# A change to a kernel

A Trainium2 kernel in Tile. Each change is traced through the code before it is run; then its result is given, and at the end why.

## The inputs

From the reference program:

~~~python
D_MODEL = 1024
BATCH = 1
SEQ = 512
DEPTH = 1
CHUNK = 64
N_META = 16
Q_BLOCK = 128
HEAD_DIM = 64
ROPE_DIM = HEAD_DIM // 4
ROPE_THETA = 500000.0
SB_HEADS = 8
DSA_HEADS = 8
KV_LATENT = 128
NOPE_DIM = HEAD_DIM - ROPE_DIM
IDX_HEADS = 8
IDX_DIM = 64
TOPK_MAX = 256
N_GROUPS = 4
EXP_PER_GROUP = 8
N_EXPERTS = N_GROUPS * EXP_PER_GROUP
TOP_E = 2
D_EXPERT = 512
EXPERT_BLOCK = 128
NORM_EPS = 1e-6
SB_W = SB_HEADS * HEAD_DIM
DSA_W = DSA_HEADS * HEAD_DIM
SPLITS = (SB_W, SB_W, SB_W, DSA_W, KV_LATENT, ROPE_DIM, IDX_HEADS * IDX_DIM, IDX_DIM, IDX_HEADS, D_MODEL, D_MODEL)
IN_WIDTH = 3 * SB_W + DSA_W + KV_LATENT + ROPE_DIM + IDX_HEADS * IDX_DIM + IDX_DIM + IDX_HEADS + 2 * D_MODEL
kernel_name = "hybrid_sb_dsa_hmoe_meta"
_drawn_inputs = setup_inputs
def setup_inputs(seed: int = 0) -> dict:
    key = jax.random.key(seed)
    ks = jax.random.split(key, 20)
    f32 = jnp.float32
    nrm = lambda k, shape, s: jax.random.normal(k, shape, f32) * s
    return {
        "x": nrm(ks[0], (BATCH, SEQ, D_MODEL), 1.0),
        "meta_tokens": nrm(ks[1], (N_META, D_MODEL), 1.0),
        "norm_mix_g": 1.0 + nrm(ks[2], (DEPTH, D_MODEL), 0.02),
        "w_in": nrm(ks[3], (DEPTH, D_MODEL, IN_WIDTH), D_MODEL ** -0.5),
        "w_uk": nrm(ks[4], (DEPTH, DSA_HEADS, KV_LATENT, NOPE_DIM), KV_LATENT ** -0.5),
        "w_uv": nrm(ks[5], (DEPTH, DSA_HEADS, KV_LATENT, HEAD_DIM), KV_LATENT ** -0.5),
        "w_up_a": nrm(ks[6], (DEPTH, SB_W, D_MODEL), SB_W ** -0.5),
        "w_up_b": nrm(ks[7], (DEPTH, DSA_W, D_MODEL), DSA_W ** -0.5),
        "w_o": nrm(ks[8], (DEPTH, D_MODEL, D_MODEL), D_MODEL ** -0.5),
        "norm_ffn_g": 1.0 + nrm(ks[9], (DEPTH, D_MODEL), 0.02),
        "w_group": nrm(ks[10], (DEPTH, D_MODEL, N_GROUPS), D_MODEL ** -0.5),
        "b_group": nrm(ks[11], (DEPTH, N_GROUPS), 0.01),
        "w_router": nrm(ks[12], (DEPTH, D_MODEL, N_EXPERTS), D_MODEL ** -0.5),
        "b_router": nrm(ks[13], (DEPTH, N_EXPERTS), 0.01),
        "w1": nrm(ks[14], (DEPTH, N_EXPERTS, D_MODEL, D_EXPERT), D_MODEL ** -0.5),
        "w3": nrm(ks[15], (DEPTH, N_EXPERTS, D_MODEL, D_EXPERT), D_MODEL ** -0.5),
        "w2": nrm(ks[16], (DEPTH, N_EXPERTS, D_EXPERT, D_MODEL), D_EXPERT ** -0.5),
        "norm_final_g": 1.0 + nrm(ks[17], (D_MODEL,), 0.02),
    }
def setup_inputs(seed=0):
    import zlib
    import numpy as np
    out = dict(_drawn_inputs(seed))
    spreads = {}
    factors = {'b_group': 3.206, 'b_router': 3.251, 'norm_final_g': 2.873}
    for name, (base, spread) in spreads.items():
        noise = np.random.default_rng([zlib.crc32(name.encode()), seed]).standard_normal(out[name].shape)
        drawn = base * np.exp(spread * noise) if base else spread * noise
        out[name] = __import__('jax').numpy.asarray(drawn.astype(out[name].dtype))
    for name, factor in factors.items():
        out[name] = (out[name] * factor).astype(out[name].dtype)
    return out
~~~

## The kernel

This version passes the check below. Parts that the changes do not touch are left out, as marked.

~~~python
from contextlib import ExitStack
import numpy as np
import concourse.bass as bass
import concourse.tile as tile
from concourse import mybir
from concourse._compat import with_exitstack
F32 = mybir.dt.float32
F32R = mybir.dt.float32r
F16 = mybir.dt.float16
BF16 = mybir.dt.bfloat16
I32 = mybir.dt.int32
U32 = mybir.dt.uint32
AF = mybir.ActivationFunctionType
ALU = mybir.AluOpType
AX = mybir.AxisListType
D = 1024
T = 512
NM = 16
NK = T + NM
NB = 4
NHEAD = 8
HD = 64
NE = 32
DE = 512
EPS = 1e-6
NEG = -1e30
SLOT = 4224
CAP = 64
MAX_OV = 16
O_QA, O_KA, O_VA, O_QB, O_CKV, O_QI, O_KI, O_GA, O_GB = 0, 512, 1024, 1536, 2048, 2192, 2704, 2776, 3800
C_ID, C_I128, C_COS, C_SIN, C_TOK, C_THR, C_TOKB, C_ONCE = 0, 128, 256, 296, 336, 344, 352, 360
C_MASK, C_ROPE, C_N = 360, 488, 616
# ... lines 33 to 40 left out
    half = 8
# ... lines 42 to 54 left out
def halves(n):
    return [(0, n)] if n <= 512 else [(0, n // 2), (n // 2, n)]
LATE = 2
GATES_A = [4, 4, 4, 4]
TOPK = [(3,), (2,), (1, 0), ()]
class Body:
    def __init__(self, ctx, tc, aps):
# ... lines 62 to 64 left out
        self.cp = ent(tc.tile_pool(name="cp", bufs=1))
        self.big = ent(tc.tile_pool(name="big", bufs=1))
        self.sm = ent(tc.tile_pool(name="sm", bufs=2))
        self.ps = ent(tc.tile_pool(name="ps", bufs=1, space=bass.MemoryType.PSUM))
        self.dr = ent(tc.tile_pool(name="dr", bufs=1, space=bass.MemoryType.DRAM))
# ... lines 70 to 77 left out
    def nm(self, s):
        self.n += 1
        return f"{s}{self.n}"
    def R(self, shape, dt=F32, s="r"):
        return self.big.tile(shape, dt, name=self.nm(s), tag="R", bufs=self.NR)
    def W(self, shape, dt=F32R, s="w"):
        return self.big.tile(shape, dt, name=self.nm(s), tag="W", bufs=self.NW)
    def P(self, shape, dt=F32, s="p"):
        return self.big.tile(shape, dt, name=self.nm(s), tag="P", bufs=self.NP)
    def A(self, shape, dt=F32, s="a"):
        return self.big.tile(shape, dt, name=self.nm(s), tag="A", bufs=self.NA)
    def H(self, shape, dt=F32, s="h"):
        return self.big.tile(shape, dt, name=self.nm(s), tag="H", bufs=self.NH)
    NR, NW, NP, NA, NH = 24, 11, 5, 4, 8
    def mm(self):
        return self.ps.tile([128, 512], F32, name=self.nm("mm"), tag="mm", bufs=5)
    def tr(self):
        return self.ps.tile([128, 512], F32, name=self.nm("tr"), tag="tr", bufs=2)
    def av(self):
        return self.ps.tile([128, 512], F32, name=self.nm("av"), tag="av", bufs=1)
    def S(self, shape, dt=F32, s="s", bufs=2, tag=None):
        return self.sm.tile(shape, dt, name=self.nm(s), tag=tag or s, bufs=bufs)
    def C(self, shape, dt=F32, s="c"):
        return self.cp.tile(shape, dt, name=self.nm(s), tag=self.nm(s), bufs=1)
    def queue(self, shape, *pieces, how=None, tile=None):
        self.loads.append((shape, pieces, tile or self.R))
        self.how.append(how or {})
    def run_ahead(self, n=None):
        want = min(len(self.loads), self.taken + (self.ahead if n is None else n))
        while len(self.issued) < want:
            shape, pieces, tile = self.loads[len(self.issued)]
            t = tile(shape, F32, "raw")
            for dst, src in pieces:
                self.nc.sync.dma_start(dst(t), src)
            self.issued.append(t)
    def take(self):
        self.run_ahead(max(self.ahead, 1))
        t = self.issued[self.taken]
        self.issued[self.taken] = None
        self.taken += 1
        self.run_ahead()
        return t
    def one(self):
        return self.pull(1)[0]
    def pull(self, k):
        while len(self.pre) < k + self.la and self.taken < len(self.loads):
            how = self.how[self.taken]
            raw = self.take()
            self.pre.append(raw if how == "raw" else self.split(raw, **how))
        r, self.pre = self.pre[:k], self.pre[k:]
        return r
    def split(self, raw, n=None, eng=None):
        nc = self.nc
        hi, lo = [self.W([128] + list(raw.shape[1:])) for _ in range(2)]
        r, h, l = (raw, hi, lo) if n is None else [t[:, :, :n] for t in (raw, hi, lo)]
        nc.scalar.activation(h, r, AF.Copy)
        (eng or nc.vector).tensor_tensor(l, r, h.bitcast(F32), ALU.subtract)
        return hi, lo
    def pair_split(self, hi, lo, src, scale=None):
        if scale is None:
            self.nc.scalar.activation(hi, src, AF.Copy)
            return self.nc.vector.tensor_tensor(lo, src, hi.bitcast(F32), ALU.subtract)
        else:
            self.nc.scalar.activation(hi, src, AF.Copy, scale=scale)
            self.nc.vector.scalar_tensor_tensor(lo, src, scale, hi.bitcast(F32), op0=ALU.mult, op1=ALU.subtract)
    def setup(self):
# ... lines 144 to 148 left out
        self.idt = cs[:, C_ID:C_ID + 128]
# ... lines 150 to 159 left out
        self.nhalf = self.C([128, 1], F32, "nhalf")
        nc.gpsimd.memset(self.nhalf, -0.5)
        self.gat = [self.dr.tile([128, 8, 512], F32, name=f"gate{i}", tag=f"gate{i}") for i in range(2)]
        self.u2d = self.dr.tile([T, D], F32, name="u2d", tag="u2d")
        win = a["w_in"].rearrange("(c p) n -> p c n", p=128)
        def unit(*cols, eng=None):
            for kh in range(2):
                pc, at = [], 0
                for c0, n in cols:
                    pc.append((lambda t, at=at, n=n: t[:, :, at:at + n],
                               win[:, 4 * kh:4 * kh + 4, c0:c0 + n]))
                    at += n
                self.queue([128, 4, 256], *pc, how=dict(n=at) if at < 256 else dict(eng=eng))
        def unit128(c0):
            self.queue([128, 8, 128], (lambda t: t, win[:, :, c0:c0 + 128]), how=dict(eng=nc.gpsimd) if c0 >= O_GA else None)
# ... lines 175 to 182 left out
        n = 0
        def gates(k):
            nonlocal n
            for i in range(n, n + k):
                unit128((O_GA if i < 8 else O_GB) + 128 * (i % 8))
            n += k
        def ups(w):
            v = a[w].rearrange("(c p) n -> p c n", p=128)
            for nh in range(2):
                for kp in range(2):
                    self.queue([128, 2, 512], (lambda t: t, v[:, 2 * kp:2 * kp + 2, 512 * nh:512 * nh + 512]))
                yield
        for g in range(4):
# ... lines 196 to 198 left out
            else:
                unit((O_QB, 256))
                unit((O_QB + 256, 256))
            gates(GATES_A[g])
        ua = ups("w_up_a")
        for g in range(4):
            if g < 2:
                next(ua)
        ub = ups("w_up_b")
        next(ub)
        next(ub)
        v = a["w_o"].rearrange("(c p) n -> p c n", p=128)
        for c in range(8):
            self.queue([128, 1, 1024], (lambda t: t, v[:, c:c + 1, :]))
        self.expert_at = len(self.loads)
        pcs = [self.expert_pieces(a["w1"][e], a["w3"][e], a["w2"][e]) for e in self.experts()]
        order = []
        for e in range(NE):
            last = iter(pcs[e - 1][8:] if e > 0 else [])
            for g, c in enumerate(self.spread(e)):
                order += pcs[e][2 * g:2 * g + 2]
                order += [next(last) for _ in range(c)]
        order += pcs[NE - 1][8:]
        for i, (shape, src) in enumerate(order):
            self.queue(shape, (lambda t: t, src), tile=self.home(i))
    def home(self, i):
        first = "R" * 12 + "P" * 4 + "RRWRRWWWWRRWWRRPWW"
        if i < len(first):
            k = first[i]
        else:
            ring = first.replace("P", "")
            k = ring[(i - len(first)) % len(ring)]
        return {"R": self.R, "P": self.P, "W": self.wraw}[k]
    def wraw(self, shape, dt, s):
        return self.W(shape, dt, s)
    def experts(self):
        return [i // 2 + 16 * (i % 2) for i in range(NE)]
    def spread(self, e):
        return [0] * 4 if e == 0 else [0, 1, 1, 2]
    def expert_pieces(self, w1, w3, w2):
        v1, v3 = [w.rearrange("(p c) f -> p c f", p=128) for w in (w1, w3)]
        r = [([128, 2, 512], v[:, 2 * g:2 * g + 2, :]) for g in range(4) for v in (v1, v3)]
        v = w2.rearrange("(p c) f -> p c f", p=128)
        return r + [([128, 1, 1024], v[:, g:g + 1, :]) for g in range(4)]
    def rstd(self, x, rows=128):
        nc = self.nc
        junk = self.A([128, D], F32, "junk")
        ss = self.S([128, 1], F32, "ss")
        nc.scalar.activation(junk[:rows], x, AF.Square, accum_out=ss[:rows])
        ms = self.S([128, 1], F32, "ms")
        nc.vector.tensor_scalar(ms[:rows], ss[:rows], 1.0 / D, EPS, op0=ALU.mult, op1=ALU.add)
        rs = self.S([128, 1], F32, "rs")
        nc.gpsimd.tensor_tensor(rs[:rows], ms[:rows], self.nhalf[:rows], ALU.pow)
        return rs
    def warm(self):
        nc = self.nc
        z = self.H([128, 512], BF16, "zero")
        nc.vector.memset(z, 0.0)
        p = self.mm()
        for i in range(10):
            nc.tensor.matmul(p, z[:, 0:128], z, start=True, stop=True)
# ... lines 260 to 265 left out
        xs = []
# ... lines 267 to 302 left out
    def ust(self, c, b):
        if b < NB:
            cols = slice(NM + 128 * b, NM + 128 * b + 128)
            return self.uH[c // 2][:, c % 2, cols], self.uL[c // 2][:, c % 2, cols]
        return self.umH[:, c, :], self.umL[:, c, :]
    def proj_nat(self, blocks, n, evac):
        nc = self.nc
        w = self.pull(2)
        for i, b in enumerate(blocks):
# ... lines 312 to 319 left out
            evac(b, o)
    def proj_t(self, evac, keys=False):
        nc = self.nc
        hi, lo = self.pull(1)[0]
# ... lines 324 to 344 left out
    def cossin(self, b0, nb):
        r = []
        for c in (C_COS, C_SIN):
            r.append(self.cs[:, c + 8 * b0:c + 8 * (b0 + nb)].rearrange("p (b f) -> p b f", b=nb))
        return r
# ... lines 350 to 354 left out
        def evac(b, p):
            nc.scalar.activation(cn[:, b, :] if b < NB else cm[:, 0, :], p, AF.Copy)
# ... lines 357 to 392 left out
    def nat_q(self):
# ... lines 394 to 404 left out
        return t
    def q_pair_from_nat(self, t, g, scale):
        p = self.tr()
        for b in range(4):
            self.nc.tensor.transpose(p[:, 128 * b:128 * b + 128], t[b // 2][:, b % 2, 128 * g:128 * g + 128], self.idt)
        return self.q_pair(p, scale)
    def q_pair(self, p, scale):
        q = self.P([128, 2, 512], F32R, "Q")
        nc = self.nc
        for i, (s, d) in enumerate(((slice(0, 64), slice(64, 128)), (slice(64, 128), slice(0, 64)))):
            nc.scalar.activation(q[s, i], p[s], AF.Copy, scale=scale)
            nc.vector.scalar_tensor_tensor(q[d, i], p[s], scale, q[s, i].bitcast(F32), op0=ALU.mult, op1=ALU.subtract)
        return q
    def logits(self, q, i, j, hl, diag=False):
        nc = self.nc
        r = []
# ... lines 421 to 431 left out
    OFF = [0, 144, 416, 816]
    def stage_scores(self):
        nc = self.nc
        self.sc = self.cp.tile([128, 1344], F32, name="score", tag="score", bufs=1)
# ... lines 436 to 472 left out
    def v_tiles(self):
        v = [self.R([128, 8, 128], F32R, "V") for _ in range(4)]
        vm = self.R([128, 8, 128], F32R, "VM")
        self.nc.gpsimd.memset(vm.bitcast(F32), 0.0)
        return v, vm
    def v_put(self, v, vm, b, p, h0, nh):
        src = p.rearrange("p (h f) -> p h f", h=nh)
        if b < NB:
# ... lines 481 to 525 left out
    def gate_unit(self):
        u = self.gate_n
        self.gate_n += 1
        nc = self.nc
        def evac(x0, x1, p):
            s = self.H([128, 512], F32, "gst")
            nc.scalar.activation(s, p, AF.Copy)
            nc.scalar.dma_start(self.gat[u // 8][:, u % 8, :], s)
        self.proj_t(evac)
    def a_values(self):
        v, vm = self.v_tiles()
        for u in range(2):
            self.proj_nat(list(range(5)), 256, lambda b, p: self.v_put(v, vm, b, p, 4 * u, 4))
        self.va = v, vm
        self.ya = []
# ... lines 541 to 545 left out
        def evk(x0, x1, p):
            for i in range(2):
                s = slice(64 * i, 64 * i + 64)
                for d in (s, slice(64 - 64 * i, 128 - 64 * i)):
                    nc.scalar.activation(hl[i][d, 0, x0:x1], p[s], AF.Copy)
                for d in (s, slice(64 - 64 * i, 128 - 64 * i)):
                    nc.vector.tensor_tensor(hl[i][d, 1, x0:x1], p[s], hl[i][s, 0, x0:x1].bitcast(F32), ALU.subtract)
        self.proj_t(evk, keys=True)
        return qs[0], hl
    WID = [NM + 128 * (j + 1) for j in range(4)]
    PLACE = {3: (0, 0), 2: (1, 0), 1: (2, 0), 0: (2, 544)}
    LEN = [1056, 800, 832]
    def view(self, t, j):
        k, o = self.PLACE[j]
        return t[k][:, o:o + 2 * self.WID[j]].rearrange("p (i n) -> p i n", i=2)
# ... lines 561 to 607 left out
    def b_keys(self):
        nc, a = self.nc, self.a
        uk = self.A([128, 8, 128], F32, "uk")
        nc.gpsimd.memset(uk, 0.0)
        for r in range(2):
            nc.scalar.dma_start(uk[:, :, 64 * r + 16:64 * r + 64], a["w_uk"].rearrange("h c n -> c h n"))
        self.uk = self.R([128, 8, 128], F32R, "ukH"), self.R([128, 8, 128], F32R, "ukL")
        self.pair_split(self.uk[0], self.uk[1], uk)
# ... lines 616 to 692 left out
        self.ss = self.C([128, NB, 2], F32, "ss2")
        self.rs = self.C([128, NB], F32, "rs")
        self.X = [self.A([128, D], F32, "X") for _ in range(2)]
# ... lines 696 to 698 left out
        def product(b, nh, c, w):
            sh, sl = self.zH[c // 2][:, c % 2, 128 * b:128 * b + 128], self.zL[c // 2][:, c % 2, 128 * b:128 * b + 128]
            for k, (s, m) in enumerate(((sh, w[0]), (sh, w[1]), (sl, w[0]))):
                nc.tensor.matmul(acc[b][nh], s, m[:, 0, 512 * nh:512 * nh + 512], start=(c == 0 and k == 0), stop=(c == 7 and k == 2))
# ... lines 703 to 718 left out
    def route_setup(self):
# ... lines 720 to 730 left out
        self.rt = self.cp.tile([128, 1344], F32, name="route", tag="score", bufs=1)
# ... lines 732 to 752 left out
        junk = self.A([128, 512], F32, "junk")
        nc.scalar.activation(junk, h, AF.Square, accum_out=self.ss[:, b, nh:nh + 1])
# ... lines 755 to 765 left out
        ms = self.S([128, 1], F32, "ms2")
        nc.vector.tensor_tensor(ms, self.ss[:, b, 0:1], self.ss[:, b, 1:2], ALU.add)
        nc.vector.tensor_scalar(ms, ms, 1.0 / D, EPS, op0=ALU.mult, op1=ALU.add)
        rs = self.rs[:, b:b + 1]
# ... lines 770 to 814 left out
        self.par = self.S([128, 8], F32, "par", bufs=1)
        col = self.S([128, 8], F32, "col", bufs=1)
        nc.vector.tensor_scalar(self.par, ef, 16.0, None, op0=ALU.is_ge)
# ... lines 818 to 821 left out
    def busy(self, n):
        p = self.mm()
        for _ in range(n):
            self.nc.tensor.matmul(p, self.idb, self.io512.bitcast(BF16)[:, 0:512], start=True, stop=True)
    def gates(self):
        nc = self.nc
        d = self.S([128, NB, 6], F32, "gd", bufs=1)
        nc.vector.tensor_tensor(d[:, :, 0:4], self.lg[:, :, 0:4], self.gm.unsqueeze(2).to_broadcast([128, NB, 4]), ALU.subtract)
        nc.vector.tensor_tensor(d[:, :, 4:6], self.e8[:, :, 0:2], self.e8[:, :, 0:1].to_broadcast([128, NB, 2]), ALU.subtract)
        nc.scalar.activation(d, d, AF.Exp)
        return d
    def tables(self, d):
        nc, cs = self.nc, self.cs
        n8 = [128, NB, 2, 32]
        v = self.S([128, 8], F32, "v", bufs=1)
        t = self.H(n8, F32, "look")
        nc.vector.tensor_tensor(t, self.eh, self.val.unsqueeze(2).to_broadcast(n8), ALU.mult)
        nc.vector.tensor_reduce(v, t.rearrange("p b k e -> p (b k) e"), axis=AX.X, op=ALU.add)
        out = self.S([128, 8], F32, "out", bufs=1)
        nc.vector.tensor_scalar(out, v, float(CAP), 1024.0, op0=ALU.is_gt, op1=ALU.mult)
        nc.vector.scalar_tensor_tensor(v, v, -1.0, out, op0=ALU.add, op1=ALU.add)
        nc.vector.scalar_tensor_tensor(v, self.par, float(CAP), v, op0=ALU.mult, op1=ALU.add)
        s = self.S([128, NB, 2], F32, "gs2", bufs=1)
        nc.vector.tensor_reduce(s[:, :, 0], d[:, :, 0:4], axis=AX.X, op=ALU.add)
        nc.vector.tensor_reduce(s[:, :, 1], d[:, :, 4:6], axis=AX.X, op=ALU.add)
        den = self.S([128, NB], F32, "den", bufs=1)
        nc.vector.tensor_tensor(den, s[:, :, 0], s[:, :, 1], ALU.mult)
        nc.vector.reciprocal(den, den)
        self.vec = self.S([128, NB, 2, 3], F32, "vec", bufs=1)
        nc.scalar.activation(self.vec[:, :, :, 0], cs[:, C_TOK:C_TOK + NB].unsqueeze(2).to_broadcast([128, NB, 2]), AF.Copy)
        nc.scalar.activation(self.vec[:, :, :, 2], self.rs.unsqueeze(2).to_broadcast([128, NB, 2]), AF.Copy)
        nc.vector.tensor_tensor(self.vec[:, :, :, 1], d[:, :, 4:6], den.unsqueeze(2).to_broadcast([128, NB, 2]), ALU.mult)
        io = cs[:, C_I128:C_I128 + 128]
        n = [128, 8, 3, 16]
        cv = self.H(n, F32, "cv")
        nc.vector.tensor_tensor(cv, self.cb.unsqueeze(2).to_broadcast(n),
                                self.vec.rearrange("p b k n -> p (b k) n").unsqueeze(3).to_broadcast(n), ALU.mult)
        tp = self.av()[:, 0:48]
        for q in range(2):
            rh = self.H([128, 4, 128], F32, "rowoh")
            n = [128, 4, 128]
            nc.vector.tensor_tensor(rh, io.unsqueeze(1).to_broadcast(n), v[:, 4 * q:4 * q + 4].unsqueeze(2).to_broadcast(n), ALU.is_equal)
            for k in range(4):
                i = 4 * q + k
                nc.tensor.matmul(tp, rh[:, k, :], cv[:, i].rearrange("p k n -> p (k n)"), start=(i == 0), stop=(i == 7))
        swish = self.S([128, 8], F32, "swish", bufs=1)
        nc.scalar.activation(swish, self.par, AF.Silu)
        self.tab = self.C([128, 2, 16], F32, "tab")
        nc.vector.tensor_copy(self.tab.rearrange("p k n -> p (k n)"), tp[:, 0:32])
        self.rss = self.C([128, 2, 16], F32, "rss")
        self.gate = self.C([128, 2, 16], F32, "gates")
        self.tks = self.C([128, 2, 16], F32, "tks")
        for r in range(2):
            for n in range(2):
                nc.vector.tensor_copy(self.rss[64 * n:64 * n + 64, r, :], tp[64 * r:64 * r + 64, 32:48])
                nc.vector.tensor_copy(self.gate[64 * n:64 * n + 64, r, :], tp[64 * r:64 * r + 64, 16:32])
                nc.vector.tensor_copy(self.tks[64 * n:64 * n + 64, r, :], tp[64 * r:64 * r + 64, 0:16])
        it = self.S([128, 16], F32, "itab", bufs=1)
        nc.vector.tensor_scalar(it, self.tab[:, 0], 0.0, 4095.0, op0=ALU.is_equal, op1=ALU.mult)
        self.idx = self.C([128, 16], I32, "idx")
        nc.vector.scalar_tensor_tensor(self.idx, self.tab[:, 0], -1.0, it, op0=ALU.add, op1=ALU.add)
    def overflow(self):
        nc, cs = self.nc, self.cs
        cnt = self.av()[:, 0:32]
        for b in range(NB):
            nc.tensor.matmul(cnt, self.onesb, self.os[:, b, :], start=(b == 0), stop=(b == NB - 1))
        thr = cs[:, C_THR:C_THR + 7]
        gt = self.H([128, 32, 7], F32, "cgt")
        nc.vector.tensor_tensor(gt, cnt.unsqueeze(2).to_broadcast([128, 32, 7]), thr.unsqueeze(1).to_broadcast([128, 32, 7]), ALU.is_gt)
        ex = self.H([128, 32], F32, "extra")
        nc.vector.tensor_reduce(ex, gt, axis=AX.X, op=ALU.add)
        en = self.H([128, 32], F32, "exend")
        nc.vector.tensor_tensor_scan(en, ex, ex, 0.0, ALU.add, ALU.max)
        st = self.H([128, 32], F32, "exst")
        nc.vector.tensor_tensor(st, en, ex, ALU.subtract)
        self.nov = self.C([1, 1], I32, "nov")
        nc.vector.tensor_copy(self.nov, en[0:1, 31:32])
        sh = [128, MAX_OV, 32]
        o1 = self.H(sh, F32, "ovo1")
        o2 = self.H(sh, F32, "ovo2")
        i0 = cs[:, C_I128:C_I128 + MAX_OV].unsqueeze(2).to_broadcast(sh)
        nc.vector.tensor_tensor(o1, i0, st.unsqueeze(1).to_broadcast(sh), ALU.is_ge)
        nc.vector.tensor_tensor(o2, i0, en.unsqueeze(1).to_broadcast(sh), ALU.is_lt)
        nc.vector.tensor_tensor(o1, o1, o2, ALU.mult)
        nc.vector.tensor_tensor(o2, o1, cs[:, C_I128:C_I128 + 32].unsqueeze(1).to_broadcast(sh), ALU.mult)
        self.ov = self.C([128, 2, MAX_OV], F32, "ov")
        nc.vector.tensor_reduce(self.ov[:, 0, :], o2, axis=AX.X, op=ALU.add)
        nc.vector.tensor_tensor(o2, i0, st.unsqueeze(1).to_broadcast(sh), ALU.subtract)
        nc.vector.tensor_tensor(o2, o1, o2, ALU.mult)
        nc.vector.tensor_reduce(self.ov[:, 1, :], o2, axis=AX.X, op=ALU.add)
        nc.vector.tensor_scalar(self.ov[:, 1, :], self.ov[:, 1, :], 1.0, float(CAP), op0=ALU.add, op1=ALU.mult)
        self.ove = self.C([1, MAX_OV], I32, "ove")
        nc.vector.tensor_copy(self.ove, self.ov[0:1, 0, :])
    def few_rows(self, val, nr):
        nc = self.nc
        n = nr * CAP
        s = self.H([128, NB, nr, CAP], BF16, "S")
        m = [128, NB, nr, CAP]
        i1 = self.cs[:, C_I128 + 1:C_I128 + 1 + CAP].unsqueeze(1).unsqueeze(1).to_broadcast(m)
        nc.vector.tensor_tensor(s, i1, val.unsqueeze(3).to_broadcast(m), ALU.is_equal)
        tp = self.av()[0:n, 0:1]
        st = [s[:, b].rearrange("p r n -> p (r n)") for b in range(NB)]
        for b in range(NB):
            for k in range(2):
                nc.tensor.matmul(tp, st[b], self.tokb[:, NB * k + b:NB * k + b + 1], start=(b + k == 0), stop=(b + k == NB))
        ix = self.S([128, 1], I32, "ixr")
        self.last_dve = nc.vector.tensor_scalar(ix[0:n], tp, 4095.0, None, op0=ALU.add)
        return st, tp, ix
    def gather(self, x, ix, n):
        self.nc.gpsimd.indirect_dma_start(
            out=x[0:n], out_offset=None, in_=self.u2d[:, :],
            in_offset=bass.IndirectOffsetOnAxis(ap=ix, axis=0), bounds_check=T - 1, oob_is_err=False)
    def tokens(self, tk, st):
        self.nc.gpsimd.tensor_scalar(st, self.io512, tk, None, op0=ALU.is_equal)
        return st
    def x_turn(self, x):
        nc = self.nc
        xv = x.rearrange("t (p c) -> t c p", c=8)
        ps = []
        for q in range(2):
            p = self.tr()
            for i in range(4):
                nc.tensor.transpose(p[:, 128 * i:128 * i + 128], xv[:, 4 * q + i, :], self.idt)
            ps.append(p.rearrange("p (c r n) -> p c r n", c=4, r=2))
        return ps
    def x_copy(self, ps):
        xs = self.A([128, 8, 2, 64], F32, "xs")
        self.nc.scalar.activation(xs[:, 0:4], ps[0], AF.Copy)
        self.nc.vector.tensor_copy(xs[:, 4:8], ps[1])
        return xs
    def up_step(self, p, xs, par, g, w1, w3):
        for c in range(2):
            k = 2 * g + c
            for r, w in ((0, w3), (64, w1)):
                self.nc.tensor.matmul(p[r:r + 64], xs[:, k, par], w[:, c, :], start=(k == 0), stop=(k == 7))
    def gated(self, p, rs):
        g1 = self.H([64, 512], F32, "g1")
        self.nc.scalar.activation(g1, p[64:128], AF.Silu, scale=rs[64:128])
        hid = self.H([64, 512], F32, "hid")
        self.nc.vector.scalar_tensor_tensor(hid, p[0:64], rs[0:64], g1, op0=ALU.mult, op1=ALU.mult)
        return hid.rearrange("t (p c) -> t c p", c=4)
    def turned(self, hid, r):
        nc = self.nc
        p = self.tr()
        for c in range(4):
            nc.tensor.transpose(p[:, 64 * c:64 * c + 64], hid[:, c, :], self.idt[:64, :64])
        t = self.hT[r]
        nc.scalar.activation(t, p[:, 0:256].rearrange("p (c n) -> p c n", c=4), AF.Copy)
        return t
    def down_piece(self, ht, w2, o, c):
        for n in range(2):
            self.nc.tensor.matmul(o[64 * n:64 * n + 64], ht[:, c, :], w2[:, 0, 512 * n:512 * n + 512], start=(c == 0), stop=(c == 3))
    def scaled(self, o, gate):
        y = self.P([128, 2, 512], F32R, "Y")
        self.pair_split(y[:, 0], y[:, 1], o, gate)
        return y
    def to_tokens(self, ps, b, st, y, first, last):
        for j in range(2):
            for n in range(2):
                r = slice(64 * n, 64 * n + 64)
                self.nc.tensor.matmul(ps[n], st[r, 128 * b:128 * b + 128], y[r, j, :], start=(first and j == 0), stop=(last and j == 1))
    def stage_moe(self):
        nc = self.nc
        self.hT = [self.H([128, 4, 64], F32, "hT") for _ in range(2)]
        with self.tc.manual_schedule(engines={nc.tensor.engine, nc.scalar.engine, nc.vector.engine}):
            _, _, ix = self.few_rows(self.val[:, :, 0::16], 2)
            self.gather(self.X[0], ix[:, 0:1], 128)
            self.busy(12)
            self.tables(self.gates())
            self.busy(8)
            xs = self.x_copy(self.x_turn(self.X[0]))
            hid, self.kept = None, []
            for e in range(NE):
                if e == NE - 2:
                    self.gf = self.A([128, D], F32, "gfin")
                    nc.gpsimd.dma_start(self.gf, self.a["norm_final_g"].partition_broadcast(128))
                xs, hid = self.expert(e, xs, hid)
                if e == 5:
                    self.overflow()
            self.ending(hid)
        n = nc.values_load(self.nov[0:1, 0:1], min_val=0, max_val=MAX_OV - 1)
        with self.tc.For_i(0, n, 1) as i:
            self.overflow_block(i)
    def expert(self, e, xs, hid):
        nc = self.nc
        pr, par = divmod(e, 2)
        nx = xs
        if par == 0 and pr + 1 < NE // 2:
            self.gather(self.X[(pr + 1) % 2], self.idx[:, pr + 1:pr + 2], 128)
        c = 0
        p = self.mm()
        for g, k in enumerate(self.spread(e)):
            self.up_step(p, xs, par, g, self.take(), self.take())
            if g == 0 and hid is not None:
                ht = self.turned(hid, (e - 1) % 2)
                o = self.mm()
            if g == 1 and par == 1 and e < NE - 1:
                nx = self.x_copy(self.x_turn(self.X[(pr + 1) % 2]))
            if g == 3:
                hid = self.gated(p, self.rss[:, par, pr:pr + 1])
            for _ in range(k):
                self.down_piece(ht, self.take(), o, c)
                c += 1
            if len(self.kept) == 2:
                self.arrived((g + 2) % 4)
            if e == NE - 1 and g == 2:
                self.last = {2: (self.av(), self.mm())}
                self.stay(2)
        if len(self.kept) == 2:
            self.kept = []
        if c == 4:
            self.near(o, e - 1)
        return nx, hid
    def arrived(self, b):
        ps = [self.mm() for _ in range(2)]
        for k in range(2):
            self.to_tokens(ps, b, *self.kept[k], k == 0, k == 1)
        for n in range(2):
            h = self.h[b][:, 512 * n:512 * n + 512]
            self.nc.vector.tensor_tensor(h, ps[n], h, ALU.add)
    def stay(self, b):
        for n in range(2):
            self.nc.tensor.matmul(self.last[b][n], self.idt, self.h[b][:, 512 * n:512 * n + 512], start=True, stop=False)
    def near(self, o, e):
        p, r = divmod(e, 2)
        if r == 0:
            self.st = self.W([128, 2, T], F32R, "ST")
        st = self.tokens(self.tks[:, r, p:p + 1], self.st[:, r])
        self.kept.append((st, self.scaled(o, self.gate[:, r, p:p + 1])))
    def ending(self, hid):
        nc = self.nc
        last = self.last
        last[3] = self.tr(), self.mm()
        self.stay(3)
        ht = self.turned(hid, 1)
        o = self.mm()
        for c, b in enumerate((2, 3, 0, None)):
            self.down_piece(ht, self.take(), o, c)
            if b == 0:
                last[b] = self.mm(), self.mm()
            if b is not None:
                self.to_tokens(last[b], b, *self.kept[0], b == 0, False)
        for n in range(2):
            nc.tensor.matmul(last[0][n], self.idt, self.h[0][:, 512 * n:512 * n + 512], start=False, stop=False)
        self.near(o, NE - 1)
        self.norm_setup()
        for b in (2, 3, 0):
            self.to_tokens(last[b], b, *self.kept[1], False, True)
        last[1] = self.tr(), self.mm()
        for k in range(2):
            self.to_tokens(last[1], 1, *self.kept[k], k == 0, k == 1)
        h1 = [self.h[1][:, 512 * n:512 * n + 512] for n in range(2)]
        for n in range(2):
            nc.vector.tensor_tensor(h1[n], last[1][n], h1[n], ALU.add)
        for b in (2, 3, 0):
            self.norm(b, last[b])
        self.norm(1, h1)
        for b in (2, 3, 0):
            for n in range(2):
                nc.scalar.activation(self.h[b][:, 512 * n:512 * n + 512], last[b][n], AF.Copy)
    def norm_setup(self):
        self.ss = self.S([128, NB, 2], F32, "sso", bufs=1)
    def norm(self, b, h):
        nc, a, ss = self.nc, self.a, self.ss
        for n in range(2):
            junk = self.H([128, 512], F32, "junk")
            nc.scalar.activation(junk, h[n], AF.Square, scale=1.0 / 32, accum_out=ss[:, b, n:n + 1])
            if n == 0:
                nc.gpsimd.tensor_scalar(ss[:, b, 0:1], ss[:, b, 0:1], EPS, None, op0=ALU.add)
        ms = self.S([128, 1], F32, "ms2n", bufs=4)
        nc.gpsimd.tensor_tensor(ms, ss[:, b, 1:2], ss[:, b, 0:1], ALU.add)
        rs = self.S([128, 1], F32, "rs2n", bufs=4)
        nc.gpsimd.tensor_tensor(rs, ms, self.nhalf, ALU.pow)
        o = self.R([128, D], F32, "out")
        for n in range(2):
            c = slice(512 * n, 512 * n + 512)
            nc.vector.scalar_tensor_tensor(o[:, c], h[n], rs[:, 0:1], self.gf[:, c], op0=ALU.mult, op1=ALU.mult)
        nc.sync.dma_start(a["out"][128 * b:128 * b + 128, :], o)
    def overflow_block(self, i):
        nc, a, cs = self.nc, self.a, self.cs
        e = nc.sync.value_load(self.ove[0:1, bass.ds(i, 1)], min_val=0, max_val=NE - 1)
        ov = self.S([128, 2], F32, "ovi", bufs=1)
        for k in range(2):
            nc.vector.tensor_copy(ov[:, k:k + 1], self.ov[:, k, bass.ds(i, 1)])
        oh = self.S([128, 32], F32, "ovh", bufs=1)
        nc.vector.tensor_scalar(oh, cs[:, C_I128:C_I128 + 32], ov[:, 0:1], None, op0=ALU.is_equal)
        n = [128, NB, 32]
        t = self.H(n, F32, "ovt")
        val = self.S([128, NB], F32, "ovv", bufs=1)
        gt = self.S([128, NB, 3], F32, "ovg", bufs=1)
        nc.vector.tensor_copy(gt[:, :, 1], self.rs)
        nc.vector.tensor_copy(gt[:, :, 2], cs[:, C_TOK:C_TOK + NB])
        nc.vector.tensor_tensor(t, self.val, oh.unsqueeze(1).to_broadcast(n), ALU.mult)
        nc.vector.tensor_reduce(val, t, axis=AX.X, op=ALU.add)
        nc.vector.tensor_scalar(val, val, ov[:, 1:2], None, op0=ALU.subtract)
        e2 = self.S([128, NB, 2], F32, "ove2", bufs=1)
        nc.vector.tensor_scalar(e2, self.ef, ov[:, 0:1], None, op0=ALU.is_equal)
        nc.vector.tensor_tensor(e2, e2, self.vec[:, :, :, 1], ALU.mult)
        nc.vector.tensor_reduce(gt[:, :, 0], e2, axis=AX.X, op=ALU.add)
        _, _, ix = self.few_rows(val.unsqueeze(2), 1)
        self.gather(self.X[0], ix[0:64, 0:1], 64)
        one = self.H([128, NB, CAP], F32, "S")
        m = [128, NB, CAP]
        nc.vector.tensor_tensor(one, cs[:, C_I128 + 1:C_I128 + 1 + CAP].unsqueeze(1).to_broadcast(m), val.unsqueeze(2).to_broadcast(m), ALU.is_equal)
        gp = self.av()[0:64, 0:3]
        for b in range(NB):
            nc.tensor.matmul(gp, one[:, b], gt[:, b], start=(b == 0), stop=(b == NB - 1))
        gs = self.S([128, 3], F32, "gs", bufs=1)
        for n in range(2):
            nc.vector.tensor_copy(gs[64 * n:64 * n + 64], gp)
        st = self.tokens(gs[:, 2:3], self.H([128, T], F32R, "ST"))
        xs = self.x_copy(self.x_turn(self.X[0]))
        w = [a[k][bass.ds(e, 1)].rearrange("o r f -> (o r) f") for k in ("w1", "w3", "w2")]
        pieces = iter(self.expert_pieces(*w))
        def get():
            shape, src = next(pieces)
            t = self.R(shape, F32, "raw")
            nc.sync.dma_start(t, src)
            return t
        p = self.mm()
        for g in range(4):
            self.up_step(p, xs, 0, g, get(), get())
        ht = self.turned(self.gated(p, gs[:, 1:2]), 0)
        o = self.mm()
        for c in range(4):
            self.down_piece(ht, get(), o, c)
        y = self.scaled(o, gs[:, 0:1])
        self.norm_setup()
        for b in range(NB):
            ps = [self.mm() for _ in range(2)]
            self.to_tokens(ps, b, st, y, True, True)
            h = [self.h[b][:, 512 * n:512 * n + 512] for n in range(2)]
            for n in range(2):
                nc.vector.tensor_tensor(h[n], ps[n], h[n], ALU.add)
            self.norm(b, h)
@with_exitstack
def block_kernel(ctx: ExitStack, tc: tile.TileContext, **aps):
    s = Body(ctx, tc, aps)
    s.warm()
    s.setup()
    s.stage_u()
    s.stage_c()
    s.stage_scores()
    hp = tc.high_priority
    aw = s.a_weights(*s.a_qk())
    s.a_values()
    for g in range(4):
        if g < 3:
            nxt = s.a_weights(*s.a_qk())
        else:
            nat = s.nat_q()
            s.b_keys()
            nxt = s.b_weights(nat, 0)
        with hp(offset=100):
            s.attend(aw, *s.va, g, "ya", s.ya)
        for _ in range(GATES_A[g]):
            s.gate_unit()
        for j in TOPK[g]:
            s.stage_topk(j)
        aw = nxt
    s.b_values()
    for g in range(4):
        if g < 3:
            nxt = s.b_weights(nat, g + 1)
        with hp(offset=200):
            s.attend(aw, *s.vb, g, "yb", s.yb)
        if g == 0:
            s.gt = [s.gate_load(0)]
        if g < 2:
            s.up_half(0, g)
        aw = nxt
    s.gt.append(s.gate_load(1))
    s.up_half(1, 0)
    s.up_half(1, 1)
    s.ahead = 10
    s.stage_o()
    s.ahead = s.NR + s.NW
    s.stage_moe()
_INS = ["x", "meta_tokens", "norm_mix_g", "w_in", "w_uk", "w_uv", "w_up_a", "w_up_b", "w_o", "norm_ffn_g",
        "w_group", "b_group", "w_router", "b_router", "w1", "w3", "w2", "norm_final_g"]
_LAYERED = ("norm_mix_g", "w_in", "w_uk", "w_uv", "w_up_a", "w_up_b", "w_o", "norm_ffn_g",
            "w_group", "b_group", "w_router", "b_router", "w1", "w3", "w2", "x")
def kernel(**inputs):
# ... lines 1205 to 1209 left out
    for name in _INS:
        a = _np.ascontiguousarray(inputs[name])
        arrays[f"in_{name}"] = a
        ap = nc.dram_tensor(f"in_{name}", a.shape, mybir.dt.from_np(a.dtype), kind="ExternalInput").ap()
# ... lines 1214 to 1216 left out
    aps["consts"] = nc.dram_tensor("in_consts", c.shape, F32, kind="ExternalInput").ap()
    out = nc.dram_tensor("out", (1, T, D), F32, kind="ExternalOutput").ap()
# ... lines 1219 to 1224 left out
~~~

## The check

Each version is built for the chip and then run in the instruction-level simulator with its race detector on. The run must end, and the outputs must be finite and agree with the reference within bounds. A version can fail by a data race, a semaphore race, a deadlock, NaN or inf, wrong values, a read of memory that it has not written, or a refusal by the build. The simulator fills memory that was never written with NaN and refuses most reads of bytes that still belong to an earlier tile. Tile gives a tile its slot at its first write; tiles of one tag take their slots in the order in which the code first writes them, while other ready work may be reordered; a deadlock over slots is found when the kernel is built.

## Change 1, to the kernel above

~~~diff
--- before.py
+++ after.py
@@ -213,16 +213,20 @@
         self.expert_at = len(self.loads)
         pcs = [self.expert_pieces(a["w1"][e], a["w3"][e], a["w2"][e]) for e in self.experts()]
         order = []
-        for e in range(NE):
-            last = iter(pcs[e - 1][8:] if e > 0 else [])
-            for g, c in enumerate(self.spread(e)):
-                order += pcs[e][2 * g:2 * g + 2]
-                order += [next(last) for _ in range(c)]
-        order += pcs[NE - 1][8:]
+        for p in range(NE // 2):
+            for t in range(8):
+                r, g = divmod(t, 4)
+                order += pcs[2 * p + r][2 * g:2 * g + 2]
+                if p > 0 and t in (1, 2):
+                    order += [pcs[2 * p - 2 + r][8 + c] for c in (2 * t - 2, 2 * t - 1) for r in range(2)]
+        last = [a["w2"][e].rearrange("(p c) f -> p c f", p=128) for e in self.experts()[-2:]]
+        for n in range(2):
+            for q in range(2):
+                order += [([128, 2, 512], v[:, 2 * q:2 * q + 2, 512 * n:512 * n + 512]) for v in last]
         for i, (shape, src) in enumerate(order):
             self.queue(shape, (lambda t: t, src), tile=self.home(i))
     def home(self, i):
-        first = "R" * 12 + "P" * 4 + "RRWRRWWWWRRWWRRPWW"
+        first = "R" * 12 + "P" * 4 + "RRWRRWWWWRRWWRRPWWW"
         if i < len(first):
             k = first[i]
         else:
@@ -233,8 +237,6 @@
         return self.W(shape, dt, s)
     def experts(self):
         return [i // 2 + 16 * (i % 2) for i in range(NE)]
-    def spread(self, e):
-        return [0] * 4 if e == 0 else [0, 1, 1, 2]
     def expert_pieces(self, w1, w3, w2):
         v1, v3 = [w.rearrange("(p c) f -> p c f", p=128) for w in (w1, w3)]
         r = [([128, 2, 512], v[:, 2 * g:2 * g + 2, :]) for g in range(4) for v in (v1, v3)]
@@ -868,14 +870,11 @@
         nc.scalar.activation(swish, self.par, AF.Silu)
         self.tab = self.C([128, 2, 16], F32, "tab")
         nc.vector.tensor_copy(self.tab.rearrange("p k n -> p (k n)"), tp[:, 0:32])
+        self.tks, self.gate = self.tab[:, 0], self.tab[:, 1]
         self.rss = self.C([128, 2, 16], F32, "rss")
-        self.gate = self.C([128, 2, 16], F32, "gates")
-        self.tks = self.C([128, 2, 16], F32, "tks")
         for r in range(2):
             for n in range(2):
                 nc.vector.tensor_copy(self.rss[64 * n:64 * n + 64, r, :], tp[64 * r:64 * r + 64, 32:48])
-                nc.vector.tensor_copy(self.gate[64 * n:64 * n + 64, r, :], tp[64 * r:64 * r + 64, 16:32])
-                nc.vector.tensor_copy(self.tks[64 * n:64 * n + 64, r, :], tp[64 * r:64 * r + 64, 0:16])
         it = self.S([128, 16], F32, "itab", bufs=1)
         nc.vector.tensor_scalar(it, self.tab[:, 0], 0.0, 4095.0, op0=ALU.is_equal, op1=ALU.mult)
         self.idx = self.C([128, 16], I32, "idx")
@@ -960,29 +959,27 @@
         hid = self.H([64, 512], F32, "hid")
         self.nc.vector.scalar_tensor_tensor(hid, p[0:64], rs[0:64], g1, op0=ALU.mult, op1=ALU.mult)
         return hid.rearrange("t (p c) -> t c p", c=4)
-    def turned(self, hid, r):
+    def turned(self, hid, t):
         nc = self.nc
         p = self.tr()
         for c in range(4):
             nc.tensor.transpose(p[:, 64 * c:64 * c + 64], hid[:, c, :], self.idt[:64, :64])
-        t = self.hT[r]
         nc.scalar.activation(t, p[:, 0:256].rearrange("p (c n) -> p c n", c=4), AF.Copy)
-        return t
-    def down_piece(self, ht, w2, o, c):
+    def down(self, ht, w2, o, c):
         for n in range(2):
-            self.nc.tensor.matmul(o[64 * n:64 * n + 64], ht[:, c, :], w2[:, 0, 512 * n:512 * n + 512], start=(c == 0), stop=(c == 3))
-    def scaled(self, o, gate):
+            for r, w in enumerate(w2):
+                self.nc.tensor.matmul(o[n][64 * r:64 * r + 64], ht[:, r, c, :], w[:, 0, 512 * n:512 * n + 512], start=(c == 0), stop=(c == 3))
+    def scaled(self, o, gate, rows=128):
         y = self.P([128, 2, 512], F32R, "Y")
-        self.pair_split(y[:, 0], y[:, 1], o, gate)
-        return y
-    def to_tokens(self, ps, b, st, y, first, last):
+        self.pair_split(y[:rows, 0], y[:rows, 1], o[:rows], gate)
+        return y[:rows]
+    def to_tokens(self, ps, b, st, y, first=True):
         for j in range(2):
-            for n in range(2):
-                r = slice(64 * n, 64 * n + 64)
-                self.nc.tensor.matmul(ps[n], st[r, 128 * b:128 * b + 128], y[r, j, :], start=(first and j == 0), stop=(last and j == 1))
+            self.nc.tensor.matmul(ps, st[:, 128 * b:128 * b + 128], y[:, j, :], start=(first and j == 0), stop=(j == 1))
     def stage_moe(self):
         nc = self.nc
-        self.hT = [self.H([128, 4, 64], F32, "hT") for _ in range(2)]
+        self.hT = [self.H([128, 2, 4, 64], F32, "hT") for _ in range(2)]
+        self.ST = self.W([128, 2, T], F32R, "ST")
         with self.tc.manual_schedule(engines={nc.tensor.engine, nc.scalar.engine, nc.vector.engine}):
             _, _, ix = self.few_rows(self.val[:, :, 0::16], 2)
             self.gather(self.X[0], ix[:, 0:1], 128)
@@ -990,95 +987,117 @@
             self.tables(self.gates())
             self.busy(8)
             xs = self.x_copy(self.x_turn(self.X[0]))
-            hid, self.kept = None, []
-            for e in range(NE):
-                if e == NE - 2:
+            hid = None
+            for p in range(NE // 2):
+                if p == NE // 2 - 1:
                     self.gf = self.A([128, D], F32, "gfin")
                     nc.gpsimd.dma_start(self.gf, self.a["norm_final_g"].partition_broadcast(128))
-                xs, hid = self.expert(e, xs, hid)
-                if e == 5:
+                xs, hid = self.pair(p, xs, hid)
+                if p == 2:
                     self.overflow()
             self.ending(hid)
         n = nc.values_load(self.nov[0:1, 0:1], min_val=0, max_val=MAX_OV - 1)
         with self.tc.For_i(0, n, 1) as i:
             self.overflow_block(i)
-    def expert(self, e, xs, hid):
-        nc = self.nc
-        pr, par = divmod(e, 2)
+    def pair(self, p, xs, hid):
+        nc = self.nc
         nx = xs
-        if par == 0 and pr + 1 < NE // 2:
-            self.gather(self.X[(pr + 1) % 2], self.idx[:, pr + 1:pr + 2], 128)
-        c = 0
-        p = self.mm()
-        for g, k in enumerate(self.spread(e)):
-            self.up_step(p, xs, par, g, self.take(), self.take())
-            if g == 0 and hid is not None:
-                ht = self.turned(hid, (e - 1) % 2)
-                o = self.mm()
-            if g == 1 and par == 1 and e < NE - 1:
-                nx = self.x_copy(self.x_turn(self.X[(pr + 1) % 2]))
+        more = p + 1 < NE // 2
+        if more:
+            self.gather(self.X[(p + 1) % 2], self.idx[:, p + 1:p + 2], 128)
+        for t in range(8):
+            r, g = divmod(t, 4)
+            if g == 0:
+                up = self.mm()
+            self.up_step(up, xs, r, g, self.take(), self.take())
+            if t == 0 and p > 0:
+                self.turned(hid, self.hT[(p - 1) % 2][:, 1])
+                o = [self.mm() for _ in range(2)]
+            if t in (1, 2) and p > 0:
+                for c in (2 * t - 2, 2 * t - 1):
+                    self.down(self.hT[(p - 1) % 2], [self.take(), self.take()], o, c)
+                if t == 2:
+                    st = self.near(p - 1)
+                    ys = [self.scaled(o[n], self.gate[:, p - 1:p]) for n in range(2)]
+            if t == 4:
+                self.turned(hid, self.hT[p % 2][:, 0])
+            if t == 5 and more:
+                nx = self.x_copy(self.x_turn(self.X[(p + 1) % 2]))
             if g == 3:
-                hid = self.gated(p, self.rss[:, par, pr:pr + 1])
-            for _ in range(k):
-                self.down_piece(ht, self.take(), o, c)
-                c += 1
-            if len(self.kept) == 2:
-                self.arrived((g + 2) % 4)
-            if e == NE - 1 and g == 2:
-                self.last = {2: (self.av(), self.mm())}
-                self.stay(2)
-        if len(self.kept) == 2:
-            self.kept = []
-        if c == 4:
-            self.near(o, e - 1)
+                hid = self.gated(up, self.rss[:, r, p:p + 1])
+            if t >= 4 and p > 0:
+                self.arrived(t - 4, st, ys)
         return nx, hid
-    def arrived(self, b):
+    def near(self, p):
+        return self.tokens(self.tks[:, p:p + 1], self.ST[:, p % 2])
+    def arrived(self, b, st, ys):
         ps = [self.mm() for _ in range(2)]
-        for k in range(2):
-            self.to_tokens(ps, b, *self.kept[k], k == 0, k == 1)
+        for n in range(2):
+            self.to_tokens(ps[n], b, st, ys[n])
         for n in range(2):
             h = self.h[b][:, 512 * n:512 * n + 512]
             self.nc.vector.tensor_tensor(h, ps[n], h, ALU.add)
-    def stay(self, b):
-        for n in range(2):
-            self.nc.tensor.matmul(self.last[b][n], self.idt, self.h[b][:, 512 * n:512 * n + 512], start=True, stop=False)
-    def near(self, o, e):
-        p, r = divmod(e, 2)
-        if r == 0:
-            self.st = self.W([128, 2, T], F32R, "ST")
-        st = self.tokens(self.tks[:, r, p:p + 1], self.st[:, r])
-        self.kept.append((st, self.scaled(o, self.gate[:, r, p:p + 1])))
     def ending(self, hid):
         nc = self.nc
-        last = self.last
-        last[3] = self.tr(), self.mm()
-        self.stay(3)
-        ht = self.turned(hid, 1)
-        o = self.mm()
-        for c, b in enumerate((2, 3, 0, None)):
-            self.down_piece(ht, self.take(), o, c)
-            if b == 0:
-                last[b] = self.mm(), self.mm()
-            if b is not None:
-                self.to_tokens(last[b], b, *self.kept[0], b == 0, False)
-        for n in range(2):
-            nc.tensor.matmul(last[0][n], self.idt, self.h[0][:, 512 * n:512 * n + 512], start=False, stop=False)
-        self.near(o, NE - 1)
-        self.norm_setup()
-        for b in (2, 3, 0):
-            self.to_tokens(last[b], b, *self.kept[1], False, True)
-        last[1] = self.tr(), self.mm()
-        for k in range(2):
-            self.to_tokens(last[1], 1, *self.kept[k], k == 0, k == 1)
-        h1 = [self.h[1][:, 512 * n:512 * n + 512] for n in range(2)]
-        for n in range(2):
-            nc.vector.tensor_tensor(h1[n], last[1][n], h1[n], ALU.add)
-        for b in (2, 3, 0):
-            self.norm(b, last[b])
-        self.norm(1, h1)
-        for b in (2, 3, 0):
-            for n in range(2):
-                nc.scalar.activation(self.h[b][:, 512 * n:512 * n + 512], last[b][n], AF.Copy)
+        p = NE // 2 - 1
+        ht, gate = self.hT[p % 2], self.gate[:, p:p + 1]
+        self.turned(hid, ht[:, 1])
+        st = self.near(p)
+        o = [self.mm(), None]
+        fin = [self.av()] + [self.mm() for _ in range(3)]
+        o[1] = self.mm()
+        def half(n, q):
+            w = [self.take(), self.take()]
+            for c in range(2):
+                for r in range(2):
+                    nc.tensor.matmul(o[n][64 * r:64 * r + 64], ht[:, r, 2 * q + c, :], w[r][:, c, :], start=(q + c == 0), stop=(q + c == 2))
+        def stay(b):
+            nc.tensor.matmul(fin[b], self.idt, self.h[b][:, 512:1024], start=True, stop=False)
+        out = [self.R([128, D], F32, "out") for _ in range(NB)]
+        ss = self.S([128, NB, 2], F32, "sso", bufs=1)
+        def square(b, n, x):
+            junk = self.H([128, 512], F32, "junk")
+            nc.scalar.activation(junk, x, AF.Square, scale=1.0 / 32, accum_out=ss[:, b, n:n + 1])
+        half(0, 0)
+        stay(0)
+        stay(1)
+        half(0, 1)
+        y = self.scaled(o[0], gate)
+        stay(2)
+        stay(3)
+        h0 = [self.h[b][:, 0:512] for b in range(NB)]
+        for b in range(NB):
+            ps = self.tr()
+            self.to_tokens(ps, b, st, y)
+            nc.vector.tensor_tensor(h0[b], ps, h0[b], ALU.add)
+            nc.gpsimd.tensor_tensor(out[b][:, 0:512], h0[b], self.gf[:, 0:512], ALU.mult)
+        half(1, 0)
+        square(0, 0, h0[0])
+        square(1, 0, h0[1])
+        half(1, 1)
+        y = self.scaled(o[1], gate)
+        square(2, 0, h0[2])
+        square(3, 0, h0[3])
+        nc.gpsimd.tensor_scalar(ss[:, :, 0], ss[:, :, 0], EPS, None, op0=ALU.add)
+        for b in range(NB):
+            self.to_tokens(fin[b], b, st, y, False)
+        rs = []
+        def finish(b):
+            nc.scalar.activation(out[b][:, 0:512], out[b][:, 0:512], AF.Copy, scale=rs[b])
+            nc.sync.dma_start(self.a["out"][128 * b:128 * b + 128, :], out[b])
+        for b in range(NB):
+            square(b, 1, fin[b])
+            ms = self.S([128, 1], F32, "ms2n", bufs=4)
+            nc.gpsimd.tensor_tensor(ms, ss[:, b, 1:2], ss[:, b, 0:1], ALU.add)
+            rs.append(self.S([128, 1], F32, "rs2n", bufs=4))
+            nc.gpsimd.tensor_tensor(rs[b], ms, self.nhalf, ALU.pow)
+            nc.vector.scalar_tensor_tensor(out[b][:, 512:1024], fin[b], rs[b][:, 0:1], self.gf[:, 512:1024], op0=ALU.mult, op1=ALU.mult)
+            if b >= 2:
+                finish(b - 2)
+        finish(NB - 2)
+        finish(NB - 1)
+        for b in range(NB):
+            nc.scalar.activation(self.h[b][:, 512:1024], fin[b], AF.Copy)
     def norm_setup(self):
         self.ss = self.S([128, NB, 2], F32, "sso", bufs=1)
     def norm(self, b, h):
@@ -1129,7 +1148,8 @@
         gs = self.S([128, 3], F32, "gs", bufs=1)
         for n in range(2):
             nc.vector.tensor_copy(gs[64 * n:64 * n + 64], gp)
-        st = self.tokens(gs[:, 2:3], self.H([128, T], F32R, "ST"))
+        st = self.H([128, T], F32R, "ST")
+        st = self.tokens(gs[:, 2:3], st)[0:64]
         xs = self.x_copy(self.x_turn(self.X[0]))
         w = [a[k][bass.ds(e, 1)].rearrange("o r f -> (o r) f") for k in ("w1", "w3", "w2")]
         pieces = iter(self.expert_pieces(*w))
@@ -1141,19 +1161,16 @@
         p = self.mm()
         for g in range(4):
             self.up_step(p, xs, 0, g, get(), get())
-        ht = self.turned(self.gated(p, gs[:, 1:2]), 0)
-        o = self.mm()
+        ht = self.hT[0]
+        self.turned(self.gated(p, gs[:, 1:2]), ht[:, 0])
+        o = [self.mm() for _ in range(2)]
         for c in range(4):
-            self.down_piece(ht, get(), o, c)
-        y = self.scaled(o, gs[:, 0:1])
+            self.down(ht, [get()], o, c)
+        ys = [self.scaled(o[n], gs[0:64, 0:1], 64) for n in range(2)]
         self.norm_setup()
         for b in range(NB):
-            ps = [self.mm() for _ in range(2)]
-            self.to_tokens(ps, b, st, y, True, True)
-            h = [self.h[b][:, 512 * n:512 * n + 512] for n in range(2)]
-            for n in range(2):
-                nc.vector.tensor_tensor(h[n], ps[n], h[n], ALU.add)
-            self.norm(b, h)
+            self.arrived(b, st, ys)
+            self.norm(b, [self.h[b][:, 512 * n:512 * n + 512] for n in range(2)])
 @with_exitstack
 def block_kernel(ctx: ExitStack, tc: tile.TileContext, **aps):
     s = Body(ctx, tc, aps)
~~~

### Trace

1. The hunks, in order.
- Load order: 16 pairs, each with 16 up pieces, and from pair 1 on 8 down pieces. Eight `[128, 2, 512]` pieces close the list.
- `home`: `first` gains one final W, so tags R, P and W rotate differently. `spread` goes.
- `tables`: `gate` and `tks` become views of `self.tab`.
- `turned`, `down`, `scaled`, `to_tokens`: two experts are stacked on 128 rows, with `o` in two banks of tag mm and `y` one per half width.
- `stage_moe`: `hT` tiles are `[128, 2, 4, 64]` in tag H. One `self.ST` of tag W replaces one ST per pair.
- `pair` replaces `expert`. `near`, `arrived` and `ending` are rewritten.
- `overflow_block`: `st` is cut to 64 rows, with two `o` banks and `arrived`.

2. Load order against take order. Pair 0 takes 0..15. In pair 1, t=0 takes 16, 17; t=1 takes 18, 19 and then 20..23; t=2 takes 24, 25 and then 26..29; t=3 takes 30, 31; t=4 takes 32, 33; t=5 takes 34, 35. In the list the down pieces run `c` outside and `r` inside, as `[self.take(), self.take()]` inside `for c` does. The total is 256 + 120 + 8 = 384, equal to the old 256 + 128. The last eight run n, q, expert, which is the order of `half(0,0)`, `half(0,1)`, `half(1,0)`, `half(1,1)`. The pieces match their consumers.

3. Table views. `rowoh` places a value at row `v` with 64 added by `self.par`, so rows 64r.. of `tp` belong to expert r. The old copies took exactly `tp[64 * r:64 * r + 64]`; now those rows stay in place and `y` has expert r at rows 64r, because `down` writes `o[n][64 * r:64 * r + 64]`. `self.tab` is written by `tensor_copy` before `idx` and before any `near`. Columns 0 (token) and 1 (gate) agree with `vec`. The values agree.

4. PSUM in `pair`. Tag mm has 5 banks. At t=0 there are `up` and two `o`. At t=2 both `o` are read by `scaled`; at t=3 `up` is read by `gated`; at t=4 a new `up` and two `ps` per `arrived` come. The live count stays within 5. The two `start` matmuls in one bank `o[n]` lie on rows 0..63 and 64..127; the Trainium skill's PSUM page states that `first_mm` clears per bank and 32-partition quadrant, so they do not clear each other's bits. In `ending`, `o[0]`, three `fin` and `o[1]` make 5, with `fin[0]` in av and `ps` in tr. No excess.

5. Tag H and `hT`. Each is 2 × 4 × 64 × 4 = 2048 bytes per partition, the size of the other H tiles. Pair 0 writes `hT[0][:, 0]` at t=4, pair 1 writes `hT[0][:, 1]` at t=0, and `down` reads both at t=1. Both halves are written before the read.

6. Tag P. P loads are 12..15 and 31; the first Y tiles are the sixth and seventh. With 5 slots they need loads 12 and 13 released, both used in pair 0. They get slots.

7. Tag W. `NW` is 11. Positions of W in the new `first`, whose 16 leading letters hold none: 18, 21, 22, 23, 24, 27, 28, 32, 33, 34, ten in all. `first` has 35 letters. Removing the five P leaves a ring of 30, with W at offsets 14, 17..20, 23, 24, 27..29. From index 35 that gives loads 49, 52, 53, 54, 55, 58, 59, 62, 63, 64. Ten ring slots plus one for ST equal 11 by count. The question is where ST stands in the order of first writes.

8. `self.ST = self.W(...)` stands at the head of `stage_moe`, but the call takes no slot; the slot comes at the first write. That write is in `tokens`, reached by `st = self.near(p - 1)` in pair 1 at t=2, after `self.take()` has returned load 29. Each `take` ends with `self.run_ahead()`, and `s.ahead = s.NR + s.NW` is 35. So at that point `taken` is 30 and loads up to index 64 have had their `dma_start` written in the code.

9. Counted from load 18, the W tiles first written before ST are therefore loads 18 through 64: ten from `first` and ten from the ring, 20 tiles. ST is the 21st in that count. With 11 slots and first writes of one tag in code order, ST has a slot only when ten of the 20 are released. The tenth is load 34; tiles 11 to 20 (loads 49..64) take the other ten slots. Load 34 is the w1 piece of t=5 in pair 1.

10. Who reads ST first? At t=4, `self.arrived(t - 4, st, ys)` calls `to_tokens`, whose matmuls have `st[:, 128 * b:128 * b + 128]` as stationary operand. The block is under `manual_schedule` with `nc.tensor.engine` among its engines, so TensorE's stream follows the code: these matmuls precede `up_step` of t=5. That `up_step` is the reader that releases load 34.

11. The cycle closes: TensorE at t=4 waits for the ST write on GpSimd; that write waits for a W slot; the slot waits for load 34 to be read at t=5, behind the waiting matmul. Could fewer loads have been issued? No: `want` is `taken + 35`, far below 384. Could ST go ahead of the later loads? Not in one tag, given the order of first writes.

12. The old numbers as a test of the count. The old ST was first written after 20 takes, with loads to 54 issued: W loads 18, 21, 22, 23, 24, 27, 28, 32, 33, 48, 51, 52, 53, 54, fourteen tiles. ST was the 15th and needed four released, up to load 23. The old `arrived` began in expert 3, when loads to 33 had been taken. So no cycle there; the same counting separates the two versions.

13. Remaining places. `out` of tag R: the ring holds 20 of 24 slots and all loads are issued well before `ending`, so four slots come. `overflow_block`: `st[0:64]` and `y[:64]` give matching contraction rows, and `gs[0:64, 0:1]` is written by the copies from `gp`. `norm` finds `self.ss` from `norm_setup`. GpSimd in `ending` reads only SBUF. Nothing earlier than the W cycle appears. The unprinted lines of `__init__` could matter by altering `NW` or the tag, which `W` shows.

14. Forecast: the values and operands agree, but the slot of ST depends on a piece consumed after ST's own first reader. This holds on every schedule that keeps TensorE's written order, so the build is expected to find a deadlock over slots of tag W.

Verdict before the run: it deadlocks (chance of passing: 6 in 100).

### Result

The version deadlocked.

~~~text
DeadlockException: Deadlock detected!
Tile raw1108_5530 (needed by I-5531, InstDMACopy from kernel.py::111) is waiting for a slot of tag 'R' of pool 'big' (bufs=24); all of that tag's slots are held by h896_4695, h897_4697, h898_4699, h899_4701, raw1063_5363, raw1064_5365, raw1065_5371, raw1066_5373, raw1067_5379, raw1068_5381, raw1069_5387, raw1070_5389, raw1074_5400, raw1075_5402, raw1077_5414, raw1078_5416, raw1082_5435, raw1083_5437, raw1085_5445, raw1089_5459, raw1097_5485, raw1098_5491, raw1101_5501, raw1102_5507.
Tile ST1009_5205 (needed by I-5523, InstTensorScalarPtr from kernel.py::934) is waiting for a slot of tag 'W' of pool 'big' (bufs=11); all of that tag's slots are held by raw1062_5361, raw1084_5443, raw1090_5461, raw1094_5475, raw1095_5477, raw1096_5483, raw1099_5493, raw1100_5499, raw1103_5509, raw1104_5515, raw1105_5517.
If the tiles on a line above must be live at the same time, raise bufs= for their tag or give some of them another tag.
  line 1237, in kernel: with tile.TileContext(nc, schedule_with_timeline_sim=True) as tc:
~~~

## Trying a fix

Steps 8 to 11 found it: ST1009_5205 is the refused ST, raw1062_5361 is load 34, and the other ten W holders are loads 49 to 64. The R line follows: raw1108_5530 waits for load 35. A repair must give ST its slot before load 18.

~~~diff
--- before.py
+++ after.py
@@ -981,4 +981,5 @@
         self.hT = [self.H([128, 2, 4, 64], F32, "hT") for _ in range(2)]
         self.ST = self.W([128, 2, T], F32R, "ST")
+        nc.gpsimd.memset(self.ST.bitcast(F32), 0.0)
         with self.tc.manual_schedule(engines={nc.tensor.engine, nc.scalar.engine, nc.vector.engine}):
             _, _, ix = self.few_rows(self.val[:, :, 0::16], 2)
~~~

The memset makes ST's first write precede load 18. ST plus the ten W loads of `first` fill 11 slots; load 49 then waits only for load 18, and each later ring load for an already placed piece. No space is added, and every ST half is overwritten before use. The early slot needs a W tile released by the output projection, which the message shows drained. The remaining risk is a hidden fault in the rewritten `ending` or `overflow_block`. Chance of passing: 86 in 100.

The patched version passed the check.

The pass confirms that an early first write gives `ST` its slot and that no other fault stops this run; whether the overflow loop ran is not shown, and the patched version was not run on a chip. The patch cures the fault. It costs a clear of the whole tile, where writing part of it would place `ST` too, and a W slot held from pair 0 on. The text above the patch is too strict in "must give ST its slot before load 18": by the count of step 9, a first write of `ST` anywhere before load 64 needs only W loads up to 33 released, and TensorE reads those before the first `arrived`. The message also names a higher `bufs=` or another tag.

## Why change 1 failed

The printed statement of the check decides the case: a tile takes its slot at its first write, not at the call, and first writes of one tag keep code order. A prefetch 35 loads deep therefore stands ahead of a tile first written in the consuming loop. Before the change, the first `ST` came 15th in its tag, counted from load 18, and needed loads only up to 23, all read before `arrived`.

On a chip. The build stops while the instructions are being ordered, so no program exists and nothing reaches a chip.

The trace in hindsight. Steps 8 to 11 decided it, and their count fits the message.

Step 13 is false in its reason for "so four slots come", though `out` does get its slots: the four slots outside the ring's 20 are held by `h896_4695`, `h897_4697`, `h898_4699`, `h899_4701`, so none of them is free. Slots for `out` come from loads already read by then, since no load remains to be issued in `ending`.

Step 5 is false in "the size of the other H tiles": `cgt` is 32 × 7 × 4 = 896 bytes per partition and `cv` is 1536.

Step 1 is false in saying that tag P rotates differently: `first.replace("P", "")` keeps P out of the ring, and its places 12 to 15 and 31 in `first` are the same before and after the change.

The step 12 recount holds. The refusal fits a TensorE stream kept in code order under `manual_schedule`, which step 10 took from the name. The table and PSUM findings of steps 3 and 4 are supported by the pass of the patched version.

To carry over. When a change moves the first write of a tile in a tag shared with prefetched loads, or alters which loads stand before it, count that tag's first writes up to the tile's own first write, not its `tile()` call, and check that no load which must be released is read only behind a reader of the tile on an in-order engine.
